# Earlier transposition of the first row half around each normalisation, with regrouped output-projection matmuls and weight-unit splitting

A Trainium2 kernel in raw Bass, reviewed for correctness before it was run.

## The reference

~~~python
import jax
import jax.numpy as jnp
from jax import lax
import numpy as np
D_MODEL = 1024
BATCH = 1
SEQ = 256
DEPTH = 2
N_HEADS = 16
HEAD_DIM = D_MODEL // N_HEADS
ROPE_DIM = HEAD_DIM // 4
ROPE_THETA = 500000.0
NSA_KV_HEADS = 4
NSA_GROUP = N_HEADS // NSA_KV_HEADS
CMP_BLOCK = 32
CMP_STRIDE = 16
CMP_HIDDEN = 256
SEL_BLOCK = 64
SEL_TOPK = 16
WINDOW = 512
NSA_Q_CHUNK = 128
NSA_Q_DIM = N_HEADS * HEAD_DIM
NSA_KV_DIM = NSA_KV_HEADS * HEAD_DIM
NSA_IN = NSA_Q_DIM + 6 * NSA_KV_DIM + 3 * N_HEADS
MOBA_BLOCK = 256
MOBA_TOPK = 3
MOBA_Q_CHUNK = 64
D_FF = -(-8 * D_MODEL // (3 * 256)) * 256
ALPHA = (2 * DEPTH) ** 0.25
BETA = (8 * DEPTH) ** -0.25
N_NSA = (DEPTH + 1) // 2
N_MOBA = DEPTH // 2
LN_EPS = 1e-5
LARGE = 1e30
kernel_name = 'hybrid_nsa_moba_deepnorm'
def rope_partial(x, pos):
    inv = ROPE_THETA ** (-jnp.arange(0, ROPE_DIM, 2, dtype=jnp.float32) / ROPE_DIM)
    ang = pos.astype(jnp.float32)[..., None] * inv
    cos = jnp.cos(ang)[:, :, None, :]
    sin = jnp.sin(ang)[:, :, None, :]
    xr = x[..., :ROPE_DIM].astype(jnp.float32)
    x1, x2 = xr[..., :ROPE_DIM // 2], xr[..., ROPE_DIM // 2:]
    rot = jnp.concatenate([x1 * cos - x2 * sin, x2 * cos + x1 * sin], axis=-1).astype(x.dtype)
    return jnp.concatenate([rot, x[..., ROPE_DIM:]], axis=-1)
def masked_softmax(s, mask):
    return jax.nn.softmax(jnp.where(mask, s, -LARGE), axis=-1)
def layer_norm(x, g, b):
    xf = x.astype(jnp.float32)
    mu = jnp.mean(xf, axis=-1, keepdims=True)
    var = jnp.mean(jnp.square(xf - mu), axis=-1, keepdims=True)
    y = (xf - mu) * lax.rsqrt(var + LN_EPS)
    return (y * g + b).astype(x.dtype)
def compress(k, pos_emb, w1, w2):
    B, S, G, hd = k.shape
    n_cmp = (S - CMP_BLOCK) // CMP_STRIDE + 1
    idx = jnp.arange(n_cmp)[:, None] * CMP_STRIDE + jnp.arange(CMP_BLOCK)[None, :]
    blocks = k[:, idx] + pos_emb[None, None, :, None, :]
    blocks = blocks.transpose(0, 3, 1, 2, 4).reshape(B, G, n_cmp, CMP_BLOCK * hd)
    return jax.nn.gelu(blocks @ w1) @ w2
def nsa_mixer(h, pos, w_in, w_o, ck_pos, ck_w1, ck_w2, cv_pos, cv_w1, cv_w2):
    B, S, _ = h.shape
    G, R, hd, CH = NSA_KV_HEADS, NSA_GROUP, HEAD_DIM, NSA_Q_CHUNK
    proj = h @ w_in
    q = rope_partial(proj[..., :NSA_Q_DIM].reshape(B, S, N_HEADS, hd), pos).reshape(B, S, G, R, hd)
    kv = proj[..., NSA_Q_DIM:NSA_Q_DIM + 6 * NSA_KV_DIM].reshape(B, S, 6, G, hd)
    gates = jax.nn.sigmoid(proj[..., NSA_Q_DIM + 6 * NSA_KV_DIM:].astype(jnp.float32)).reshape(B, S, G, R, 3)
    k_cmp = rope_partial(kv[:, :, 0], pos)
    v_cmp = kv[:, :, 1]
    k_sel = rope_partial(kv[:, :, 2], pos)
    v_sel = kv[:, :, 3]
    k_win = rope_partial(kv[:, :, 4], pos)
    v_win = kv[:, :, 5]
    kc = compress(k_cmp, ck_pos, ck_w1, ck_w2)
    vc = compress(v_cmp, cv_pos, cv_w1, cv_w2)
    n_cmp = kc.shape[2]
    cmp_start = jnp.arange(n_cmp) * CMP_STRIDE
    cmp_end = cmp_start + CMP_BLOCK - 1
    n_sel = S // SEL_BLOCK
    n_top = min(SEL_TOPK, n_sel)
    sel_ids = jnp.arange(n_sel)
    sel_start = sel_ids * SEL_BLOCK
    lo = jnp.maximum(cmp_start[:, None], sel_start[None, :])
    hi = jnp.minimum(cmp_end[:, None], sel_start[None, :] + SEL_BLOCK - 1)
    overlap = jnp.clip(hi - lo + 1, 0, None).astype(jnp.float32) / CMP_STRIDE
    ks_blk = k_sel.reshape(B, n_sel, SEL_BLOCK, G, hd).transpose(0, 3, 1, 2, 4)
    vs_blk = v_sel.reshape(B, n_sel, SEL_BLOCK, G, hd).transpose(0, 3, 1, 2, 4)
    kw_pad = jnp.pad(k_win, ((0, 0), (WINDOW, 0), (0, 0), (0, 0)))
    vw_pad = jnp.pad(v_win, ((0, 0), (WINDOW, 0), (0, 0), (0, 0)))
    scale = HEAD_DIM ** -0.5
    b_ix = jnp.arange(B)[:, None, None, None]
    g_ix = jnp.arange(G)[None, :, None, None]
    def step(c):
        qs = c * CH
        tq = qs + jnp.arange(CH)
        qc = lax.dynamic_slice_in_dim(q, qs, CH, axis=1)
        gc = lax.dynamic_slice_in_dim(gates, qs, CH, axis=1)
        s = jnp.einsum('bqgrd,bgnd->bgrqn', qc, kc).astype(jnp.float32) * scale
        m = cmp_end[None, :] <= tq[:, None]
        p_cmp = masked_softmax(s, m) * jnp.any(m, axis=-1)[:, None]
        o_cmp = jnp.einsum('bgrqn,bgnd->bqgrd', p_cmp.astype(vc.dtype), vc)
        imp = jnp.einsum('bgrqn,nj->bgqj', p_cmp, overlap)
        blk = tq // SEL_BLOCK
        causal = sel_start[None, :] <= tq[:, None]
        forced = (sel_ids[None, :] == 0) | (sel_ids[None, :] == blk[:, None]) | (sel_ids[None, :] == blk[:, None] - 1)
        score = jnp.where(forced, LARGE, jnp.where(causal, imp, -LARGE))
        _, sel = lax.top_k(score, n_top)
        kg = ks_blk[b_ix, g_ix, sel].reshape(B, G, CH, n_top * SEL_BLOCK, hd)
        vg = vs_blk[b_ix, g_ix, sel].reshape(B, G, CH, n_top * SEL_BLOCK, hd)
        kpos = sel[..., None] * SEL_BLOCK + jnp.arange(SEL_BLOCK)
        msel = (kpos <= tq[:, None, None]).reshape(B, G, 1, CH, n_top * SEL_BLOCK)
        s = jnp.einsum('bqgrd,bgqkd->bgrqk', qc, kg).astype(jnp.float32) * scale
        p = masked_softmax(s, msel)
        o_sel = jnp.einsum('bgrqk,bgqkd->bqgrd', p.astype(vg.dtype), vg)
        kwc = lax.dynamic_slice_in_dim(kw_pad, qs, CH + WINDOW, axis=1)
        vwc = lax.dynamic_slice_in_dim(vw_pad, qs, CH + WINDOW, axis=1)
        kpos_w = qs - WINDOW + jnp.arange(CH + WINDOW)
        dist = tq[:, None] - kpos_w[None, :]
        mw = (kpos_w[None, :] >= 0) & (dist >= 0) & (dist < WINDOW)
        s = jnp.einsum('bqgrd,bkgd->bgrqk', qc, kwc).astype(jnp.float32) * scale
        p = masked_softmax(s, mw)
        o_win = jnp.einsum('bgrqk,bkgd->bqgrd', p.astype(vwc.dtype), vwc)
        o = gc[..., 0:1] * o_cmp + gc[..., 1:2] * o_sel + gc[..., 2:3] * o_win
        return o.reshape(B, CH, NSA_Q_DIM).astype(h.dtype)
    out = lax.map(step, jnp.arange(S // CH))
    out = out.transpose(1, 0, 2, 3).reshape(B, S, NSA_Q_DIM)
    return out @ w_o
def moba_mixer(h, pos, w_in, w_o):
    B, S, _ = h.shape
    H, hd, CH, BLK = N_HEADS, HEAD_DIM, MOBA_Q_CHUNK, MOBA_BLOCK
    proj = h @ w_in
    q = rope_partial(proj[..., :D_MODEL].reshape(B, S, H, hd), pos)
    k = rope_partial(proj[..., D_MODEL:2 * D_MODEL].reshape(B, S, H, hd), pos)
    v = proj[..., 2 * D_MODEL:].reshape(B, S, H, hd)
    n_blk = -(-S // BLK)
    pad = n_blk * BLK - S
    kb = jnp.pad(k, ((0, 0), (0, pad), (0, 0), (0, 0))).reshape(B, n_blk, BLK, H, hd).transpose(0, 3, 1, 2, 4)
    vb = jnp.pad(v, ((0, 0), (0, pad), (0, 0), (0, 0))).reshape(B, n_blk, BLK, H, hd).transpose(0, 3, 1, 2, 4)
    kmean = jnp.mean(kb.astype(jnp.float32), axis=3)
    k_eff = min(MOBA_TOPK, max(n_blk - 1, 1))
    scale = HEAD_DIM ** -0.5
    b_ix = jnp.arange(B)[:, None, None, None]
    h_ix = jnp.arange(H)[None, :, None, None]
    blk_ids = jnp.arange(n_blk)
    def step(c):
        qs = c * CH
        tq = qs + jnp.arange(CH)
        cur = qs // BLK
        qc = lax.dynamic_slice_in_dim(q, qs, CH, axis=1)
        gate = jnp.einsum('bqhd,bhnd->bhqn', qc.astype(jnp.float32), kmean)
        gate = jnp.where(blk_ids < cur, gate, -LARGE)
        _, sel = lax.top_k(gate, k_eff)
        valid = sel < cur
        kg = kb[b_ix, h_ix, sel].reshape(B, H, CH, k_eff * BLK, hd)
        vg = vb[b_ix, h_ix, sel].reshape(B, H, CH, k_eff * BLK, hd)
        msel = jnp.broadcast_to(valid[..., None], valid.shape + (BLK,)).reshape(B, H, CH, k_eff * BLK)
        k_own = lax.dynamic_index_in_dim(kb, cur, axis=2, keepdims=False)
        v_own = lax.dynamic_index_in_dim(vb, cur, axis=2, keepdims=False)
        own_pos = cur * BLK + jnp.arange(BLK)
        mown = jnp.broadcast_to(own_pos[None, :] <= tq[:, None], (B, H, CH, BLK))
        s_sel = jnp.einsum('bqhd,bhqkd->bhqk', qc, kg).astype(jnp.float32) * scale
        s_own = jnp.einsum('bqhd,bhkd->bhqk', qc, k_own).astype(jnp.float32) * scale
        p = masked_softmax(jnp.concatenate([s_sel, s_own], axis=-1), jnp.concatenate([msel, mown], axis=-1))
        p = p.astype(vg.dtype)
        o = (jnp.einsum('bhqk,bhqkd->bqhd', p[..., :k_eff * BLK], vg)
             + jnp.einsum('bhqk,bhkd->bqhd', p[..., k_eff * BLK:], v_own))
        return o.reshape(B, CH, D_MODEL).astype(h.dtype)
    out = lax.map(step, jnp.arange(S // CH))
    out = out.transpose(1, 0, 2, 3).reshape(B, S, D_MODEL)
    return out @ w_o
def swiglu(h, wg, wu, wd):
    return (jax.nn.silu(h @ wg) * (h @ wu)) @ wd
def setup_inputs(seed: int = 0) -> dict:
    key = jax.random.key(seed)
    ks = jax.random.split(key, 20)
    def nrm(k, shape, s):
        return jax.random.normal(k, shape, jnp.float32) * s
    x = nrm(ks[0], (BATCH, SEQ, D_MODEL), 1.0)
    positions = jnp.broadcast_to(jnp.arange(SEQ, dtype=jnp.int32)[None, :], (BATCH, SEQ))
    nsa_col = np.ones((NSA_IN,), np.float32)
    for m in (1, 3, 5):
        s0 = NSA_Q_DIM + m * NSA_KV_DIM
        nsa_col[s0:s0 + NSA_KV_DIM] = BETA
    nsa_w_in = nrm(ks[1], (N_NSA, D_MODEL, NSA_IN), D_MODEL ** -0.5) * jnp.asarray(nsa_col)
    nsa_w_o = nrm(ks[2], (N_NSA, NSA_Q_DIM, D_MODEL), BETA * NSA_Q_DIM ** -0.5)
    nsa_ck_pos = nrm(ks[3], (N_NSA, CMP_BLOCK, HEAD_DIM), 0.02)
    nsa_ck_w1 = nrm(ks[4], (N_NSA, CMP_BLOCK * HEAD_DIM, CMP_HIDDEN), (CMP_BLOCK * HEAD_DIM) ** -0.5)
    nsa_ck_w2 = nrm(ks[5], (N_NSA, CMP_HIDDEN, HEAD_DIM), CMP_HIDDEN ** -0.5)
    nsa_cv_pos = nrm(ks[6], (N_NSA, CMP_BLOCK, HEAD_DIM), 0.02)
    nsa_cv_w1 = nrm(ks[7], (N_NSA, CMP_BLOCK * HEAD_DIM, CMP_HIDDEN), (CMP_BLOCK * HEAD_DIM) ** -0.5)
    nsa_cv_w2 = nrm(ks[8], (N_NSA, CMP_HIDDEN, HEAD_DIM), CMP_HIDDEN ** -0.5)
    moba_col = np.ones((3 * D_MODEL,), np.float32)
    moba_col[2 * D_MODEL:] = BETA
    moba_w_in = nrm(ks[9], (N_MOBA, D_MODEL, 3 * D_MODEL), D_MODEL ** -0.5) * jnp.asarray(moba_col)
    moba_w_o = nrm(ks[10], (N_MOBA, D_MODEL, D_MODEL), BETA * D_MODEL ** -0.5)
    ffn_wg = nrm(ks[11], (DEPTH, D_MODEL, D_FF), D_MODEL ** -0.5)
    ffn_wu = nrm(ks[12], (DEPTH, D_MODEL, D_FF), D_MODEL ** -0.5)
    ffn_wd = nrm(ks[13], (DEPTH, D_FF, D_MODEL), BETA * D_FF ** -0.5)
    ln1_g = 1.0 + nrm(ks[14], (DEPTH, D_MODEL), 0.02)
    ln1_b = nrm(ks[15], (DEPTH, D_MODEL), 0.02)
    ln2_g = 1.0 + nrm(ks[16], (DEPTH, D_MODEL), 0.02)
    ln2_b = nrm(ks[17], (DEPTH, D_MODEL), 0.02)
    return {'x': x, 'positions': positions,
            'nsa_w_in': nsa_w_in, 'nsa_w_o': nsa_w_o,
            'nsa_ck_pos': nsa_ck_pos, 'nsa_ck_w1': nsa_ck_w1, 'nsa_ck_w2': nsa_ck_w2,
            'nsa_cv_pos': nsa_cv_pos, 'nsa_cv_w1': nsa_cv_w1, 'nsa_cv_w2': nsa_cv_w2,
            'moba_w_in': moba_w_in, 'moba_w_o': moba_w_o,
            'ffn_wg': ffn_wg, 'ffn_wu': ffn_wu, 'ffn_wd': ffn_wd,
            'ln1_g': ln1_g, 'ln1_b': ln1_b, 'ln2_g': ln2_g, 'ln2_b': ln2_b}
def reference(x, positions, nsa_w_in, nsa_w_o, nsa_ck_pos, nsa_ck_w1, nsa_ck_w2,
              nsa_cv_pos, nsa_cv_w1, nsa_cv_w2, moba_w_in, moba_w_o,
              ffn_wg, ffn_wu, ffn_wd, ln1_g, ln1_b, ln2_g, ln2_b):
    for i in range(DEPTH):
        j = i // 2
        if i % 2 == 0:
            a = nsa_mixer(x, positions, nsa_w_in[j], nsa_w_o[j], nsa_ck_pos[j], nsa_ck_w1[j],
                          nsa_ck_w2[j], nsa_cv_pos[j], nsa_cv_w1[j], nsa_cv_w2[j])
        else:
            a = moba_mixer(x, positions, moba_w_in[j], moba_w_o[j])
        x = layer_norm(ALPHA * x + a, ln1_g[i], ln1_b[i])
        f = swiglu(x, ffn_wg[i], ffn_wu[i], ffn_wd[i])
        x = layer_norm(ALPHA * x + f, ln2_g[i], ln2_b[i])
    return x
_drawn_inputs = setup_inputs
def setup_inputs(seed=0):
    import zlib
    import numpy as np
    out = dict(_drawn_inputs(seed))
    spreads = {}
    factors = {'nsa_ck_pos': 32.116, 'nsa_ck_w1': 5.706, 'nsa_ck_w2': 5.522, 'nsa_cv_pos': 28.62}
    for name, (base, spread) in spreads.items():
        noise = np.random.default_rng([zlib.crc32(name.encode()), seed]).standard_normal(out[name].shape)
        drawn = base * np.exp(spread * noise) if base else spread * noise
        out[name] = jnp.asarray(drawn.astype(out[name].dtype))
    for name, factor in factors.items():
        out[name] = (out[name] * factor).astype(out[name].dtype)
    return out
~~~

## The kernel before

This version passed the check below.

Parts that the change does not touch are left out, as marked.

~~~python
import math
from contextlib import ExitStack
import numpy as np
import concourse.bass as bass
from concourse import mybir
S = 256
D = 1024
HD = 64
NH = 16
KV = 4
HALF = 2
P = 128
KT = D // P
FF = 2816
FC = 256
NFC = FF // FC
CB = 32
CS = 16
NCMP = (S - CB) // CS + 1
HID = 256
ROPE = HD // 4
THETA = 500000.0
ALPHA = (2 * 2) ** 0.25
EPS = 1e-5
SCALE = HD ** -0.5
NEG = -1e30
UNIT = 2048
SLOTS = 3
NSA_CHUNKS = 5
MOBA_CHUNKS = 6
U_NSA = 0
U_WO0 = U_NSA + 2 * NSA_CHUNKS
U_FF0 = U_WO0 + 4
U_MOBA = U_FF0 + 3 * NFC
U_WO1 = U_MOBA + 2 * MOBA_CHUNKS
U_FF1 = U_WO1 + 4
UNITS = U_FF1 + 3 * NFC
NSA_JOBS = 16
MOBA_JOBS = 8
JOBS = NSA_JOBS + MOBA_JOBS
def build(nc, x_rows, x_cols, stream, w_gates, w1, w2, cpos, positions, norms, out):
# ... lines 42 to 45 left out
    ALU = mybir.AluOpType
    ACT = mybir.ActivationFunctionType
    AX = mybir.AxisListType
    with ExitStack() as ctx:
        def sb(name, shape, dt=f32):
            return ctx.enter_context(nc.sbuf_tensor(name, shape, dt))
        def sem(name):
            return ctx.enter_context(nc.semaphore(name))
# ... lines 54 to 113 left out
        ps = ctx.enter_context(nc.psum_tensor("ps", [P, 8, 512], f32))
# ... lines 115 to 172 left out
        SMALL = 6
# ... lines 174 to 181 left out
        NSA = dict(jobs=NSA_JOBS, job=nsa_job, j0=0, a0=A_X)
        MOBA = dict(jobs=MOBA_JOBS, job=moba_job, j0=NSA_JOBS, a0=A_N1)
        MOBA_BANKS = [0, 2, 0, 2, 6, 6]
        SUM_BANK = [0, 4, 0, 4]
# ... lines 186 to 199 left out
        def _(sp):
# ... lines 201 to 205 left out
            with sp.Fori(1, UNITS // SLOTS) as t:
                for s in range(SLOTS):
                    sp.wait_ge(lo_ready, (t - 1) * SLOTS + s + 1)
                    unit = stream[bass.ds(t * SLOTS + s, 1), :, :].rearrange("a p n -> (a p) n")
                    sp.dma_start(raw[:, s, :], unit).then_inc(raw_in[s], 16)
            for part in range(4):
                sp.wait_ge(x_ready, 12 + part + 1)
                half, at = part // 2, slice(512 * (part % 2), 512 * (part % 2 + 1))
                sp.dma_start(out[half, :, at], x[:, half, at]).then_inc(stored, 16)
            sp.wait_ge(stored, 16 * 4)
        @block.gpsimd
        def _(gp):
# ... lines 218 to 255 left out
            def roots(l):
# ... lines 257 to 262 left out
                if l < 3:
                    gp.wait_ge(x_ready, 4 * (l + 1))
                    load_gain(l + 1)
            load_gain(0)
# ... lines 267 to 275 left out
        def _(act):
# ... lines 277 to 285 left out
            def round_unit(s, arrived, used):
                act.wait_ge(raw_in[s], arrived)
                if used is not None:
                    act.wait_ge(w_used, used)
                copy(w_hi[:, s, :], raw[:, s, :]).then_inc(hi_ready, 1)
            def round_to(end):
                for u in range(units[0], end):
                    round_unit(u % SLOTS, 16 * (u // SLOTS + 1), u - SLOTS + 1 if u >= SLOTS else None)
# ... lines 294 to 299 left out
            def copy_set(k):
                act.wait_ge(turned, k + 1)
                if k == Q0:
                    act.wait_ge(consts, 2)
                copy(set_target(k, 0, HD), (win_ps if k == KW else set_ps)[0:HD]).then_inc(set_a, 1)
            def x_hi(half):
                act.wait_ge(xT_in[half], 16)
# ... lines 307 to 317 left out
            round_to(4)
            act.wait_ge(w_used, 2)
            copy(rows[:, 0, :, :], ps[:, 0:2, :]).then_inc(evac, 1)
            round_to(5)
            act.wait_ge(evac, 1)
            act.wait_ge(a_lo_ready, A_X)
            write_twice(0, 4, 8)
            act.wait_ge(roped, 1)
            write_twice(0, 0, 4).then_inc(twice_ready, 1)
            round_to(6)
            act.wait_ge(w_used, 4)
            copy(rows[:, 1, :, :], ps[:, 2:4, :], SCALE).then_inc(evac, 1)
            round_to(8)
            act.wait_ge(w_used, 6)
            copy(rows[:, 0, :, :], ps[:, 0:2, :], SCALE).then_inc(evac, 1)
            copy_set(Q0)
            round_to(9)
            act.wait_ge(hid_done, 1)
            for kv in range(2):
# ... lines 337 to 341 left out
            last.then_inc(hid_ready, 1)
            round_to(10)
            act.wait_ge(w_used, 8)
            copy(rows[:, 1, :, :], ps[:, 2:4, :]).then_inc(evac, 1)
            copy_set(Q1)
# ... lines 347 to 349 left out
            nc.scalar.activation(gates[:, :, :, :].rearrange("p h n c -> p h (n c)"),
                                 ps[:, 0, 0:96].rearrange("p (h n) -> p h n", h=HALF),
                                 ACT.Sigmoid).then_inc(gates_ready, 1)
            round_to(11)
            act.wait_ge(s_cmp_ready, 1)
            nc.scalar.activation(e_cmp[:, :, :, :], e_cmp[:, :, :, :], ACT.Exp).then_inc(e_cmp_ready, 1)
            round_to(12)
            act.wait_ge(e_cmpT_done, 1)
            copy(e_cmpT, ps[:, 0, :].rearrange("p (b h r) -> p b h r", b=2, h=HALF)).then_inc(e_cmpT_ready, 1)
            copy_set(KS)
            copy_set(KW)
            act.dma_start(x[:, :, :], x_rows).then_inc(x_in, 16)
            round_to(U_WO0 + 2)
            def attend(jobs, job, j0, a0, evacuate_values):
                def exp(i):
                    b = i % 2
# ... lines 366 to 381 left out
                exp(0)
                exp(1)
                evacuate_values()
                for i in range(jobs):
                    act.wait_ge(pT_done, j0 + i + 1)
                    if i >= 2:
                        act.wait_ge(pv_done, j0 + i - 1)
                    copy(probsT[:, i % 2, 0:512], ps[:, 4, :]).then_inc(pT_ready_a, 1)
                    if i >= 2 and job(i - 2)[4]:
                        outputs_hi(i - 2)
                    if i + 2 < jobs:
                        exp(i + 2)
                for i in range(jobs - 2, jobs):
                    if job(i)[4]:
                        outputs_hi(i)
            def norm_hi(l):
                for half in range(HALF):
                    for part in range(2):
                        act.wait_ge(xT_done, 4 * l + 2 * half + part + 1)
                        copy(a_hi[:, half, 4 * part:4 * part + 4, :],
                             ps[:, 4 - SUM_BANK[l] + 2 * half + part, :].rearrange("p (k r) -> p k r", k=4)
                             ).then_inc(a_hi_ready, 1)
            def ffn(u0, c0):
                last_chunk = NFC - 1
                def silu_of(c, whole):
                    act.wait_ge(w_used, whole)
                    nc.scalar.activation(silu[:, :, :], ps[:, 0:2, 0:FC], ACT.Silu).then_inc(silu_ready, 1)
                def hidden_hi(c):
                    act.wait_ge(hT_done, c0 + c + 1)
                    copy(last_hi[:, :, :, :] if c is last_chunk else h_hi[:, :, :, :], hT_ps).then_inc(h_hi_ready, 1)
                def round_in(c, j):
                    round_unit((u0 + j) % SLOTS, ((u0 + j) // SLOTS + 1) * 16 + c * 16, 3 * c + (u0 + j - 2))
                silu_of(0, u0 + 2)
                round_to(u0 + 4)
                hidden_hi(0)
                round_to(u0 + 5)
                with act.Fori(1, NFC - 1) as c:
                    round_in(c, 2)
# ... lines 420 to 424 left out
                c = last_chunk
                round_to(u0 + 3 * c + 3)
                silu_of(c, u0 + 3 * c + 1)
                round_to(min(UNITS, u0 + 3 * c + 4))
                hidden_hi(c)
                round_to(min(UNITS, u0 + 3 * c + 5))
            def nsa_values():
                act.wait_ge(w_used, U_WO0)
                act.wait_ge(v_zero, 1)
                copy(values[:, :, 0:1024].rearrange("p h (n t d) -> p h n t d", t=2, d=HD)[:, :, :, 1, :],
                     ps[:, 6:8, :].rearrange("p h (n d) -> p h n d", d=HD)).then_inc(evac, 1)
            def moba_values(n):
                act.wait_ge(w_used, U_MOBA + 2 * (4 + n) + 2)
                tiles = values[:, :, 768 * n:768 * (n + 1)].rearrange("p h (t c) -> p h t c", c=192)
                sums_of = ps[:, 6:8, :].rearrange("p h (t j d) -> p h t j d", j=2, d=HD)
                for j in range(2):
                    last = copy(tiles[:, :, :, 128 * j:128 * j + HD], sums_of[:, :, :, j, :])
                last.then_inc(evac, 1)
            attend(**NSA, evacuate_values=nsa_values)
            round_to(U_FF0 + 3)
            norm_hi(0)
            ffn(U_FF0, 0)
            round_to(U_MOBA + 3)
            norm_hi(1)
            for n in range(MOBA_CHUNKS - 1):
                if 2 <= n:
                    copy_set(MQ0 + n - 2)
                round_to(min(U_MOBA + 2 * n + 4, U_WO1 + 2))
                act.wait_ge(w_used, U_MOBA + 2 * n + 2)
                b = n % 2
                if n in (2, 3):
                    act.wait_ge(turned, MQ0 + n - 1)
                if n < 4:
                    copy(rows[:, b, :, :], ps[:, 2 * b:2 * b + 2, :], SCALE if n < 2 else 1.0).then_inc(evac, 1)
                else:
                    act.wait_ge(v_zero, 2)
                    moba_values(0)
                round_to(min(U_MOBA + 2 * n + 5, U_WO1 + 2))
            copy_set(MK1)
            round_to(U_WO1 + 2)
            attend(**MOBA, evacuate_values=lambda: moba_values(1))
            round_to(U_FF1 + 3)
            norm_hi(2)
            ffn(U_FF1, NFC)
        @block.vector
        def _(dve):
            steps = [0]
            units = [0]
            def link(ins):
                steps[0] += 1
                ins.then_inc(v_step, 1)
                dve.wait_ge(v_step, steps[0])
            def step(ins):
                steps[0] += 1
                ins.then_inc(v_step, 1)
                return steps[0]
            def minus(dst, a, b):
                return nc.vector.tensor_tensor(dst, a, b, ALU.subtract)
            def rest_of_unit(s, rounded):
                dve.wait_ge(hi_ready, rounded)
                minus(w_lo[:, s, :], raw[:, s, :], w_hi[:, s, :].bitcast(f32)).then_inc(lo_ready, 1)
            def rest_to(end):
                for u in range(units[0], end):
                    rest_of_unit(u % SLOTS, u + 1)
# ... lines 489 to 500 left out
            def copy_set(k):
                dve.wait_ge(turned, k + 1)
                nc.vector.tensor_copy(set_target(k, HD, P), (win_ps if k == KW else set_ps)[HD:P]).then_inc(set_v, 1)
            def x_lo(half):
                dve.wait_ge(a_hi_ready, half + 1)
                minus(a_lo[:, half, :, :].rearrange("p k r -> p (k r)"), x_cols_raw[:, half, :],
                      a_hi[:, half, :, :].rearrange("p k r -> p (k r)").bitcast(f32)).then_inc(a_lo_ready, 1)
            x_lo(0)
            rest_to(2)
            x_lo(1)
            dve.wait_ge(small_in, 16 * SMALL)
# ... lines 512 to 517 left out
            ROUND = 1.5 * 2.0 ** 23
            link(nc.vector.tensor_scalar(ang[:, 1], ang[:, 1], ROUND, None, ALU.add))
            link(nc.vector.tensor_scalar(ang[:, 1], ang[:, 1], ROUND, None, ALU.subtract))
            C1 = 6.28125
            C2 = float(np.floor((2 * math.pi - C1) * 2 ** 20) / 2 ** 20)
# ... lines 523 to 526 left out
            LIMIT = 3.1415925
            nc.vector.tensor_scalar(ang[:, 1], ang[:, 0], LIMIT, -LIMIT, ALU.min, ALU.max).then_inc(angles_ready, 1)
            rest_to(3)
            dve.wait_ge(wg_hi_ready, 1)
            minus(wg_lo[:, :, :], wg_raw[:, :, :], wg_hi[:, :, :].bitcast(f32)).then_inc(wg_lo_ready, 1)
            dve.wait_ge(sincos_ready, 1)
            nc.vector.tensor_copy(cos2[:, :, 0:8], ang[:, 2, :, 8:16])
            nc.vector.tensor_copy(cos2[:, :, 8:16], ang[:, 2, :, 8:16])
            nc.vector.tensor_scalar(sin2[:, :, 0:8], ang[:, 2, :, 0:8], -1.0, None, ALU.mult)
            link(nc.vector.tensor_copy(sin2[:, :, 8:16], ang[:, 2, :, 0:8]))
            rest_to(4)
            rotate(0, 1, 1, KV)
            rest_to(6)
            rotate(1, 2, 2, 8)
            for kv, k in ((0, KC), (1, VC)):
# ... lines 542 to 591 left out
            rest_to(12)
            def attend(jobs, job, j0, a0):
                def row_maxima(i):
                    b = i % 2
# ... lines 596 to 602 left out
                def scale_probs(i):
# ... lines 604 to 609 left out
                    for half in range(HALF):
                        keys = P * (half + 1)
                        for h in range(2):
                            at = slice(2 * P * half + h * keys, 2 * P * half + (h + 1) * keys)
                            last = nc.vector.tensor_scalar(probs[:, i % 2, at], probs[:, i % 2, at],
                                                           coef[:, j0 + i, half, h:h + 1], None, ALU.mult)
                    last.then_inc(p_scaled, 1)
                def outputs_lo(i):
                    t = job(i)[0]
                    dve.wait_ge(a_hi_ready, a0 + t + 1)
                    minus(a_lo[:, :, t, :], out_ps(t), a_hi[:, :, t, :].bitcast(f32)).then_inc(a_lo_ready, 1)
                row_maxima(0)
                row_maxima(1)
                scale_probs(0)
                for i in range(jobs):
# ... lines 625 to 630 left out
                    if i + 1 < jobs:
                        scale_probs(i + 1)
                    if i >= 2 and job(i - 2)[4]:
                        outputs_lo(i - 2)
                for i in range(jobs - 2, jobs):
                    if job(i)[4]:
                        outputs_lo(i)
            def norm(l, u, a0):
                def quarter_sums(half, part):
                    if half == 1 and (part == 1 or l % 2 == 0):
                        dve.wait_ge(w_used, u - 1 + part)
                    else:
                        dve.wait_ge(sums_done, 5 * (l // 2) + 2 * (l % 2) + 2 * half + part + 1)
                def add_residual(half, part):
                    at = slice(512 * part, 512 * (part + 1))
                    quarter_sums(half, part)
                    return step(nc.vector.scalar_tensor_tensor(x[:, half, at], x[:, half, at], ALPHA,
                                                               ps[:, SUM_BANK[l] + 2 * half + part, :], ALU.mult, ALU.add))
                def statistics(half):
                    for part in range(2):
# ... lines 651 to 655 left out
                def finish(half):
# ... lines 657 to 662 left out
                    for part in range(2):
                        at = slice(512 * part, 512 * (part + 1))
                        nc.vector.scalar_tensor_tensor(x[:, half, at], x[:, half, at], rstd[:, l, half:half + 1],
                                                       gain[:, 1, at], ALU.mult, ALU.add).then_inc(x_ready, 1)
                def columns_lo(half, part):
                    dve.wait_ge(a_hi_ready, a0 + 2 * half + part + 1)
                    minus(a_lo[:, half, 4 * part:4 * part + 4, :],
                          ps[:, 4 - SUM_BANK[l] + 2 * half + part, :].rearrange("p (k r) -> p k r", k=4),
                          a_hi[:, half, 4 * part:4 * part + 4, :].bitcast(f32)).then_inc(a_lo_ready, 1)
                dve.wait_ge(gain_in, 32 * (l + 1))
                if l == 0:
                    dve.wait_ge(x_in, 16)
                statistics(0)
                finish(0)
                if l < 3:
                    columns_lo(0, 0)
                    rest_to(u + 2)
                    columns_lo(0, 1)
                statistics(1)
                finish(1)
                if l < 3:
                    columns_lo(1, 0)
                    columns_lo(1, 1)
            def ffn(u0, c0):
                last_chunk = NFC - 1
                def hidden(c):
                    dve.wait_ge(silu_ready, c0 + c + 1)
                    nc.vector.tensor_tensor(h_rows[:, :, :], silu[:, :, :], ps[:, 0:2, FC:2 * FC],
                                            ALU.mult).then_inc(h_ready, 1)
                def hidden_lo(c):
                    dve.wait_ge(h_hi_ready, c0 + c + 1)
                    hi, lo = (last_hi[:, :, :, :], last_lo[:, :, :, :]) if c is last_chunk else (h_hi[:, :, :, :], h_lo[:, :, :, :])
                    minus(lo, hT_ps, hi.bitcast(f32)).then_inc(h_lo_ready, 1)
                def rest_in(c, j):
                    rest_of_unit((u0 + j) % SLOTS, 3 * c + (u0 + j + 1))
                hidden(0)
                rest_to(u0 + 4)
                hidden_lo(0)
                rest_to(u0 + 5)
                with dve.Fori(1, NFC - 1) as c:
                    rest_in(c, 2)
                    hidden(c)
                    rest_in(c, 3)
                    hidden_lo(c)
                    rest_in(c, 4)
                units[0] = u0 + 3 * (NFC - 1) + 2
                c = last_chunk
                rest_to(u0 + 3 * c + 3)
                hidden(c)
                rest_to(min(UNITS, u0 + 3 * c + 4))
                hidden_lo(c)
            attend(**NSA)
            rest_to(U_FF0 + 1)
            norm(0, U_FF0, A_O0)
            rest_to(U_FF0 + 3)
            ffn(U_FF0, 0)
            rest_to(U_MOBA + 1)
            norm(1, U_MOBA, A_N0)
            rest_to(U_MOBA + 3)
            for n in range(MOBA_CHUNKS - 1):
                if 2 <= n:
                    copy_set(MQ0 + n - 2)
                rest_to(min(U_MOBA + 2 * n + 4, U_WO1 + 2))
                if n < 4:
                    rotate(n % 2, NSA_CHUNKS + n + 1, NSA_CHUNKS - 1 + n + 1, 8)
                rest_to(min(U_MOBA + 2 * n + 5, U_WO1 + 2))
            copy_set(MK1)
            rest_to(U_WO1 + 2)
            attend(**MOBA)
            rest_to(U_FF1 + 1)
            norm(2, U_FF1, A_O1)
            rest_to(U_FF1 + 3)
            ffn(U_FF1, NFC)
            norm(3, UNITS, None)
        @block.tensor
        def _(pe):
            def product(dst, hi, lo, m_hi, m_lo, start, stop):
                nc.tensor.matmul(dst, hi, m_hi, start=start, stop=False)
                nc.tensor.matmul(dst, hi, m_lo, start=False, stop=False)
                return nc.tensor.matmul(dst, lo, m_hi, start=False, stop=stop)
            def rows_by_weights(u, unit, half, bank):
                s = u % SLOTS
                for k in range(4):
                    at = slice(512 * k, 512 * (k + 1))
                    kt = 4 * unit + k
                    last = product(ps[:, bank, :], a_hi[:, half, kt, :], a_lo[:, half, kt, :],
                                   w_hi[:, s, at], w_lo[:, s, at], start=kt == 0, stop=kt == KT - 1)
                return last
            def chunk(u, banks, count=None, last_use=True):
                for unit in range(2):
                    pe.wait_ge(lo_ready, (u if count is None else count) + unit + 1)
                    for half in range(HALF):
                        last = rows_by_weights(u + unit, unit, half, banks[half])
                    last.then_inc(w_used, 1)
            def half_chunk(u, unit):
                pe.wait_ge(lo_ready, u + unit + 1)
                for half in range(HALF):
                    last = rows_by_weights(u + unit, unit, half, 6 + half)
                last.then_inc(w_used, 1)
            def first_chunk(u, ready, l):
                for half in range(HALF):
                    if l is not None:
                        for part in range(2):
                            pe.wait_ge(x_ready, 4 * l + 2 * half + part + 1)
                            for k in range(4 * part, 4 * part + 4):
                                at = 512 * (4 - SUM_BANK[l]) + 1024 * half + P * k
                                last = nc.tensor.transpose(acc_flat[:, at:at + P], x[:, half, P * k:P * (k + 1)], ident[:, :])
                            last.then_inc(xT_done, 1)
                    for unit in range(2):
                        if l is None:
                            pe.wait_ge(a_lo_ready, half + 1)
                        else:
                            pe.wait_ge(a_lo_ready, ready + 2 * half + unit + 1)
                        pe.wait_ge(lo_ready, u + unit + 1)
                        last = rows_by_weights(u + unit, unit, half, half)
                        if half == 1:
                            last.then_inc(w_used, 1)
            def set_free(k):
                if k > Q0:
                    pe.wait_ge(set_a, k - 2)
                pe.wait_ge(set_v, k)
            def turn_rows(k, b):
                for t in range(4):
                    for half in range(HALF):
                        last = nc.tensor.transpose(set_ps[:, t, P * half:P * (half + 1)],
                                                   rows[:, b, half, P * t:P * (t + 1)], ident[:, :])
                last.then_inc(turned, 1)
            def turn_twice(g0, dst):
                for g in range(KV):
                    for half in range(HALF):
                        last = nc.tensor.transpose(dst[:, g, P * half:P * (half + 1)],
                                                   twice[:, half, g0 + g, :, :].rearrange("p t d -> p (t d)"), ident[:, :])
                last.then_inc(turned, 1)
            first_chunk(0, 0, None)
            chunk(2, (2, 3))
            pe.wait_ge(consts, 1)
# ... lines 799 to 807 left out
            for kv in range(2):
                for m in range(2):
                    at = (2 * kv + m) * 64
                    for j in range(CS):
                        last = nc.tensor.matmul(ps[:, 6, at:at + KV * NCMP], w1_sb[:, kv, j, P * m:P * (m + 1)],
                                                blocks[:, kv, j, :, :].rearrange("p g n -> p (g n)"),
                                                start=j == 0, stop=j == CS - 1)
# ... lines 815 to 822 left out
            for m in range(2):
                nc.tensor.matmul(ps[:, 1, 0:64], w2k_sb[:, m, :, :].rearrange("p t d -> p (t d)"),
                                 hidT[:, 0, m, :, :].rearrange("p g n -> p (g n)"), start=m == 0, stop=m == 1)
            for hb in range(2):
                for m in range(2):
                    last = nc.tensor.matmul(ps[:, 1, 64 * (hb + 1):64 * (hb + 2)], hid_rep[:, m, hb, :], w2v_sb[:, m, :],
                                            start=m == 0, stop=m == 1)
            last.then_inc(kv_cmp_done, 1)
# ... lines 831 to 839 left out
            for half in range(HALF):
                for t in range(8):
                    at = 256 * half + 32 * t
                    last = nc.tensor.matmul(ps[:, 1, at:at + 32], qT[:, t, P * half:P * (half + 1)],
                                            kcz[:, t // 2, :, :].rearrange("p t n -> p (t n)"), start=True, stop=True)
            last.then_inc(s_cmp_done, 1)
# ... lines 846 to 859 left out
            def scores(job, j0, i):
# ... lines 861 to 864 left out
                for half in range(HALF):
                    keys = P * (half + 1)
                    dst = ps[:, 2 - 2 * half + b, 0:2 * keys]
                    nc.tensor.matmul(dst, qT[:, q, P * half:P * (half + 1)], kz[:, k, :, 0:keys],
                                     start=True, stop=False)
                    last = nc.tensor.matmul(dst.rearrange("p (h k) -> p h k", h=2)[:, :, keys - P:keys],
                                            ident_b[:, :], causal[:, :, :], start=False, stop=True)
                last.then_inc(s_ready, 1)
            def turn_probs(i_all):
# ... lines 874 to 878 left out
                for h in range(2):
                    for half in range(HALF):
                        at = 256 * half + h * P * (half + 1)
                        nc.tensor.transpose(acc_flat[:, 2048 + P * (2 * h + half):2048 + P * (2 * h + half + 1)],
                                            probs[:, b, at:at + P], ident[:, :])
                for h in range(2):
                    at = 256 + h * S + P
                    last = nc.tensor.transpose(acc_flat[:, 2560 + P * h:2560 + P * (h + 1)], probs[:, b, at:at + P], ident[:, :])
                last.then_inc(pT_done, 1)
            def weigh_values(job, j0, i, a0):
                t, _, cols, first, last_one = job(i)
                b = i % 2
                pe.wait_ge(pT_ready_a, j0 + i + 1)
                pe.wait_ge(pT_ready_v, j0 + i + 1)
                if t >= 2 and first:
                    pe.wait_ge(a_lo_ready, a0 + t - 1)
                dst = ps[:, 6 + t % 2, 0:S]
                if j0 == 0 and first:
                    nc.tensor.matmul(dst, vcz[:, t // 4, 2 * (t % 4):2 * (t % 4) + 2, :].rearrange("p n d -> p (n d)"),
                                     e_cmpT[:, t // 4, :, :].rearrange("p h r -> p (h r)"), start=True, stop=False)
                for h in range(2):
                    c = slice(cols[h], cols[h] + P)
                    nc.tensor.matmul(dst, values[:, 0, c], probsT[:, b, S * h:S * (h + 1)],
                                     start=j0 > 0 and h == 0, stop=False)
                    last = nc.tensor.matmul(dst[:, P:S], values[:, 1, c], probsT[:, b, 512 + P * h:512 + P * (h + 1)],
                                            start=False, stop=last_one and h == 1)
                last.then_inc(pv_done, 1)
            def attend(jobs, job, j0, a0, u):
                for i in range(jobs):
                    if i + 2 < jobs:
                        scores(job, j0, i + 2)
                    else:
                        if i == jobs - 2:
                            pe.wait_ge(lo_ready, u + 1)
                            pe.wait_ge(a_lo_ready, a0 + 4)
                            pe.wait_ge(p_ready, j0 + jobs)
                        half = i - (jobs - 2)
                        last = rows_by_weights(u, 0, half, 2 * half)
                        if half == 1:
                            last.then_inc(w_used, 1)
                    turn_probs(j0 + i)
                    if i == 1:
                        pe.wait_ge(evac, NSA_CHUNKS + (MOBA_CHUNKS if j0 > 0 else 0))
                        if j0 == 0:
                            pe.wait_ge(e_cmpT_ready, 1)
                    if i >= 1:
                        weigh_values(job, j0, i - 1, a0)
                weigh_values(job, j0, jobs - 1, a0)
            def output_weights(u, a0):
                pe.wait_ge(lo_ready, u + 2)
                for half in range(HALF):
                    last = rows_by_weights(u + 1, 0, half, 2 * half + 1)
                last.then_inc(w_used, 1)
                pe.wait_ge(a_lo_ready, a0 + 8)
                for half in range(HALF):
                    for c in range(2):
                        pe.wait_ge(lo_ready, u + c + 3)
                        last = rows_by_weights(u + 2 + c, 1, half, 2 * half + c)
                        last.then_inc(w_used if half == 1 else sums_done, 1)
            def ffn(u0, c0, ready, l):
                def down_part(s, half, k, hi, lo, start, stop, c):
                    at = slice(1024 * k + 512 * c, 1024 * k + 512 * (c + 1))
                    return product(ps[:, 4 + 2 * half + c, :], hi[:, half, k, :], lo[:, half, k, :],
                                   w_hi[:, s, at], w_lo[:, s, at], start=start, stop=stop)
                def down(s, start):
                    for half in range(HALF):
                        for k in range(2):
                            for c in range(2):
                                last = down_part(s, half, k, h_hi, h_lo, start and k == 0, False, c)
                    last.then_inc(w_used, 1)
                def turn_hidden(c):
                    pe.wait_ge(h_ready, c0 + c + 1)
                    for half in range(HALF):
                        for t in range(2):
                            last = nc.tensor.transpose(hT_ps[:, half, t, :], h_rows[:, half, P * t:P * (t + 1)], ident[:, :])
                    last.then_inc(hT_done, 1)
                def step(c, start=False):
                    chunk(u0 + 2, (0, 1), count=3 * c + (u0 - 1))
                    pe.wait_ge(h_lo_ready, c0 + c)
                    pe.wait_ge(lo_ready, 3 * c + (u0 + 2))
                    down((u0 + 1) % SLOTS, start)
                    turn_hidden(c)
# ... lines 961 to 968 left out
                pe.wait_ge(h_lo_ready, c0 + c)
                pe.wait_ge(lo_ready, u0 + 3 * c + 2)
                for cols in range(2):
                    down_part(s_before, 0, 0, h_hi, h_lo, False, False, cols)
                turn_hidden(c)
                for cols in range(2):
                    down_part(s_before, 0, 1, h_hi, h_lo, False, False, cols)
                pe.wait_ge(h_lo_ready, c0 + NFC)
                pe.wait_ge(lo_ready, u0 + 3 * NFC)
                for cols in range(2):
                    for k in range(2):
                        last = down_part(s_last, 0, k, last_hi, last_lo, False, k == 1, cols)
                    last.then_inc(sums_done, 1)
                for k in range(2):
                    for cols in range(2):
                        last = down_part(s_before, 1, k, h_hi, h_lo, False, False, cols)
                last.then_inc(w_used, 1)
                for cols in range(2):
                    for k in range(2):
                        last = down_part(s_last, 1, k, last_hi, last_lo, False, k == 1, cols)
                    last.then_inc(sums_done if cols == 0 else w_used, 1)
            pe.wait_ge(e_cmpT_ready, 1)
            pe.wait_ge(set_a, KW - 1)
            pe.wait_ge(set_v, KW + 1)
            scores(nsa_job, 0, 0)
            scores(nsa_job, 0, 1)
            half_chunk(8, 1)
            attend(**NSA, u=U_WO0)
            output_weights(U_WO0, A_X)
            ffn(U_FF0, 0, A_O0, 0)
            for n in range(MOBA_CHUNKS - 1):
                if n == 0:
                    first_chunk(U_MOBA, A_N0, 1)
                else:
                    if n >= 2:
                        pe.wait_ge(evac, NSA_CHUNKS + n - 1)
                    b = MOBA_BANKS[n]
                    chunk(U_MOBA + 2 * n, (b, b + 1))
                if 1 <= n:
                    pe.wait_ge(roped, NSA_CHUNKS - 1 + n)
                    set_free(MQ0 + n - 1)
                    turn_rows(MQ0 + n - 1, (n - 1) % 2)
            scores(moba_job, NSA_JOBS, 0)
            scores(moba_job, NSA_JOBS, 1)
            pe.wait_ge(evac, NSA_CHUNKS + 5)
            chunk(U_MOBA + 2 * 5, (6, 7))
            set_free(MK1 + 1)
            attend(**MOBA, u=U_WO1)
            output_weights(U_WO1, A_N1)
            ffn(U_FF1, NFC, A_O1, 2)
def _unit(block):
    return block.reshape(-1, P, block.shape[-1]).transpose(1, 0, 2).reshape(P, -1)
def _columns(w, lo, hi):
    return [_unit(w[512 * i:512 * (i + 1), lo:hi]) for i in range(2)]
def _output(w):
    cols = [_columns(w, 512 * c, 512 * (c + 1)) for c in range(2)]
    return [cols[c][tiles] for tiles in range(2) for c in range(2)]
def _network(wg, wu, wd):
    units = []
    for c in range(NFC):
        at = slice(FC * c, FC * (c + 1))
        units += _columns(np.concatenate([wg[:, at], wu[:, at]], axis=1), 0, 2 * FC)
        if c > 0:
            units.append(_unit(wd[FC * (c - 1):FC * c]))
    units.append(_unit(wd[FC * (NFC - 1):]))
    return units
def kernel(x, positions, nsa_w_in, nsa_w_o, nsa_ck_pos, nsa_ck_w1, nsa_ck_w2, nsa_cv_pos, nsa_cv_w1, nsa_cv_w2,
           moba_w_in, moba_w_o, ffn_wg, ffn_wu, ffn_wd, ln1_g, ln1_b, ln2_g, ln2_b):
    import concourse.bacc as bacc
    from concourse.bass_utils import run_bass_kernel_spmd
    a = {k: np.asarray(v) for k, v in locals().items() if k not in ("bacc", "run_bass_kernel_spmd")}
    w_in, w_moba = a["nsa_w_in"][0], a["moba_w_in"][0]
    kv = NH * HD
# ... lines 1042 to 1068 left out
    for name, value in arrays.items():
        arrays[name] = np.ascontiguousarray(value)
        ins[name] = nc.dram_tensor(name, arrays[name].shape, mybir.dt.from_np(arrays[name].dtype),
                                   kind="ExternalInput").ap()
    out = nc.dram_tensor("out", [HALF, P, D], mybir.dt.float32, kind="ExternalOutput").ap()
# ... lines 1074 to 1078 left out
~~~

## The change

The change shortens the tensor engine's idle time around the first three layer norms. The output projection now finishes all of row half 0 before half 1, so the vector engine can normalise half 0 while the tensor engine works on half 1. The transposes of the normalised half 0 move into a new helper `turn_x`, issued just before the last matmul group of the preceding projection or feed-forward network. Weight rounding on the scalar and vector engines is divided so that no engine waits for a weight unit whose slot is released later than the work it should overlap.

~~~diff
--- before.py
+++ after.py
@@ -393,15 +393,18 @@
                         exp(i + 2)
                 for i in range(jobs - 2, jobs):
                     if job(i)[4]:
                         outputs_hi(i)
-            def norm_hi(l):
+            def norm_hi(l, u):
+                round_to(u + 2)
                 for half in range(HALF):
                     for part in range(2):
                         act.wait_ge(xT_done, 4 * l + 2 * half + part + 1)
                         copy(a_hi[:, half, 4 * part:4 * part + 4, :],
                              ps[:, 4 - SUM_BANK[l] + 2 * half + part, :].rearrange("p (k r) -> p k r", k=4)
                              ).then_inc(a_hi_ready, 1)
+                    if half == 0:
+                        round_to(u + 3)
             def ffn(u0, c0):
                 last_chunk = NFC - 1
                 def silu_of(c, whole):
                     act.wait_ge(w_used, whole)
@@ -440,13 +443,11 @@
                 for j in range(2):
                     last = copy(tiles[:, :, :, 128 * j:128 * j + HD], sums_of[:, :, :, j, :])
                 last.then_inc(evac, 1)
             attend(**NSA, evacuate_values=nsa_values)
-            round_to(U_FF0 + 3)
-            norm_hi(0)
+            norm_hi(0, U_FF0)
             ffn(U_FF0, 0)
-            round_to(U_MOBA + 3)
-            norm_hi(1)
+            norm_hi(1, U_MOBA)
             for n in range(MOBA_CHUNKS - 1):
                 if 2 <= n:
                     copy_set(MQ0 + n - 2)
                 round_to(min(U_MOBA + 2 * n + 4, U_WO1 + 2))
@@ -462,10 +463,9 @@
                 round_to(min(U_MOBA + 2 * n + 5, U_WO1 + 2))
             copy_set(MK1)
             round_to(U_WO1 + 2)
             attend(**MOBA, evacuate_values=lambda: moba_values(1))
-            round_to(U_FF1 + 3)
-            norm_hi(2)
+            norm_hi(2, U_FF1)
             ffn(U_FF1, NFC)
         @block.vector
         def _(dve):
             steps = [0]
@@ -674,8 +674,9 @@
                     dve.wait_ge(x_in, 16)
                 statistics(0)
                 finish(0)
                 if l < 3:
+                    rest_to(u + 1 if l % 2 == 0 else u + 2)
                     columns_lo(0, 0)
                     rest_to(u + 2)
                     columns_lo(0, 1)
                 statistics(1)
@@ -711,9 +712,9 @@
                 hidden(c)
                 rest_to(min(UNITS, u0 + 3 * c + 4))
                 hidden_lo(c)
             attend(**NSA)
-            rest_to(U_FF0 + 1)
+            rest_to(U_FF0)
             norm(0, U_FF0, A_O0)
             rest_to(U_FF0 + 3)
             ffn(U_FF0, 0)
             rest_to(U_MOBA + 1)
@@ -728,9 +729,9 @@
                 rest_to(min(U_MOBA + 2 * n + 5, U_WO1 + 2))
             copy_set(MK1)
             rest_to(U_WO1 + 2)
             attend(**MOBA)
-            rest_to(U_FF1 + 1)
+            rest_to(U_FF1)
             norm(2, U_FF1, A_O1)
             rest_to(U_FF1 + 3)
             ffn(U_FF1, NFC)
             norm(3, UNITS, None)
@@ -758,17 +759,19 @@
                 pe.wait_ge(lo_ready, u + unit + 1)
                 for half in range(HALF):
                     last = rows_by_weights(u + unit, unit, half, 6 + half)
                 last.then_inc(w_used, 1)
+            def turn_x(l, half):
+                for part in range(2):
+                    pe.wait_ge(x_ready, 4 * l + 2 * half + part + 1)
+                    for k in range(4 * part, 4 * part + 4):
+                        at = 512 * (4 - SUM_BANK[l]) + 1024 * half + P * k
+                        last = nc.tensor.transpose(acc_flat[:, at:at + P], x[:, half, P * k:P * (k + 1)], ident[:, :])
+                    last.then_inc(xT_done, 1)
             def first_chunk(u, ready, l):
                 for half in range(HALF):
-                    if l is not None:
-                        for part in range(2):
-                            pe.wait_ge(x_ready, 4 * l + 2 * half + part + 1)
-                            for k in range(4 * part, 4 * part + 4):
-                                at = 512 * (4 - SUM_BANK[l]) + 1024 * half + P * k
-                                last = nc.tensor.transpose(acc_flat[:, at:at + P], x[:, half, P * k:P * (k + 1)], ident[:, :])
-                            last.then_inc(xT_done, 1)
+                    if l is not None and half == 1:
+                        turn_x(l, half)
                     for unit in range(2):
                         if l is None:
                             pe.wait_ge(a_lo_ready, half + 1)
                         else:
@@ -923,19 +926,21 @@
                             pe.wait_ge(e_cmpT_ready, 1)
                     if i >= 1:
                         weigh_values(job, j0, i - 1, a0)
                 weigh_values(job, j0, jobs - 1, a0)
-            def output_weights(u, a0):
-                pe.wait_ge(lo_ready, u + 2)
+            def output_weights(u, a0, l):
                 for half in range(HALF):
-                    last = rows_by_weights(u + 1, 0, half, 2 * half + 1)
-                last.then_inc(w_used, 1)
-                pe.wait_ge(a_lo_ready, a0 + 8)
-                for half in range(HALF):
-                    for c in range(2):
-                        pe.wait_ge(lo_ready, u + c + 3)
-                        last = rows_by_weights(u + 2 + c, 1, half, 2 * half + c)
-                        last.then_inc(w_used if half == 1 else sums_done, 1)
+                    for unit, tiles, c in ((1, 0, 1), (2, 1, 0), (3, 1, 1)):
+                        pe.wait_ge(lo_ready, u + unit + 1)
+                        if unit == 2:
+                            pe.wait_ge(a_lo_ready, a0 + 8)
+                        if unit == 3 and half == 1:
+                            turn_x(l, 0)
+                        last = rows_by_weights(u + unit, tiles, half, 2 * half + c)
+                        if half == 1:
+                            last.then_inc(w_used, 1)
+                        elif unit > 1:
+                            last.then_inc(sums_done, 1)
             def ffn(u0, c0, ready, l):
                 def down_part(s, half, k, hi, lo, start, stop, c):
                     at = slice(1024 * k + 512 * c, 1024 * k + 512 * (c + 1))
                     return product(ps[:, 4 + 2 * half + c, :], hi[:, half, k, :], lo[:, half, k, :],
@@ -983,8 +988,10 @@
                     for cols in range(2):
                         last = down_part(s_before, 1, k, h_hi, h_lo, False, False, cols)
                 last.then_inc(w_used, 1)
                 for cols in range(2):
+                    if cols == 1 and l + 1 < 3:
+                        turn_x(l + 1, 0)
                     for k in range(2):
                         last = down_part(s_last, 1, k, last_hi, last_lo, False, k == 1, cols)
                     last.then_inc(sums_done if cols == 0 else w_used, 1)
             pe.wait_ge(e_cmpT_ready, 1)
@@ -993,9 +1000,9 @@
             scores(nsa_job, 0, 0)
             scores(nsa_job, 0, 1)
             half_chunk(8, 1)
             attend(**NSA, u=U_WO0)
-            output_weights(U_WO0, A_X)
+            output_weights(U_WO0, A_X, 0)
             ffn(U_FF0, 0, A_O0, 0)
             for n in range(MOBA_CHUNKS - 1):
                 if n == 0:
                     first_chunk(U_MOBA, A_N0, 1)
@@ -1013,9 +1020,9 @@
             pe.wait_ge(evac, NSA_CHUNKS + 5)
             chunk(U_MOBA + 2 * 5, (6, 7))
             set_free(MK1 + 1)
             attend(**MOBA, u=U_WO1)
-            output_weights(U_WO1, A_N1)
+            output_weights(U_WO1, A_N1, 2)
             ffn(U_FF1, NFC, A_O1, 2)
 def _unit(block):
     return block.reshape(-1, P, block.shape[-1]).transpose(1, 0, 2).reshape(P, -1)
 def _columns(w, lo, hi):
~~~

## The check

The check is the build for the chip, then a run in the instruction-level simulator with its race detector on. The run must end, and the outputs must be finite and agree with the reference within bounds. The ways it can end:

A. it passes
B. a data race: two accesses to the same memory (SBUF, PSUM or DRAM) that nothing orders, a PSUM bank conflict among them
C. a semaphore race: a wait that different increments can meet, or an increment or clear that is not ordered with a wait and can change what the wait sees
D. deadlock or hang: instructions wait on each other for ever, whether the build finds the cycle, the simulator stops, or the run times out
E. NaN or inf turns up in an output or on the way
F. wrong values: finite, but they differ from the reference by more than the check allows
G. a read of memory that was never written or still holds another tile's data, or an access out of bounds
H. the build refuses the kernel: no space, an operand or instruction that the hardware rules do not allow, or a check of the builder such as low-precision accumulation
I. the chip stops the program with an error

## The review, before the run

Constants: `U_WO0`=10, `U_FF0`=14, `U_MOBA`=47, `U_WO1`=59, `U_FF1`=63, three weight slots.

**Deadlock around `output_weights`, the largest risk.** Half 0 now holds units 11, 12 and 13 before any is released.
- They occupy slots 2, 0 and 1. Rounding unit 13 needs `w_used` 11, which `attend` posts after unit 10.
- The vector engine now runs only `rest_to(U_FF0)`, which is units 12 and 13. `lo_ready` reaches 14, all that PE needs.
- Half 0 posts `sums_done` 1 and 2. Half 1 posts `w_used` 12 and 13, then `turn_x(0, 0)` waits for `x_ready` 1 and 2.
- `finish(0)` posts those after `statistics(0)`, which needs only `sums_done` 1 and 2. Its visible waits do not need `w_used` 14.
- ACT's `round_to(u + 2)` rounds units 14 and 15, needing `w_used` 12 and 13, both posted before the transposes. Unit 16 needs 14 and sits behind `if half == 0`, after the half 0 copies.
- DVE's `rest_to(u + 1 ...)` needs `hi_ready` 15, and the second `rest_to(u + 2)` needs 16. Both are available.
- SP loads unit 16 once `lo_ready` is 14.

The l=2 case is the same with u=59 and `sums_done` 6 and 7.

**Deadlock at the end of the first `ffn`.** `turn_x(1, 0)` precedes the last group.
- `sums_done` 3 and 4 come from half 0, so `x_ready` 5 and 6 can be posted.
- ACT has rounded unit 48 by the end of its `ffn` with `w_used` 46, posted after `s_before`. DVE's `rest_to(49)` is therefore satisfiable.
- Unit 49 needs 47, posted after the last group; ACT waits for it only after half 0.
- `statistics(1)` needs `sums_done` 5 and `w_used` 47. PE reaches both without needing them itself.

**Counts.** `turn_x(·, 0)` runs for l=0, 1 and 2 exactly once: two `output_weights` calls and one `ffn`, with `l + 1 < 3` excluding the second. `first_chunk` keeps half 1, so `xT_done` still rises by four per norm in order. `sums_done` remains 2+3 per pair. `w_used` is still one per unit in unit order. `quarter_sums` waits for 13 and 14, which still mean banks 2 and 3 complete.

**PSUM.**
- For l=0 and 2 the transposes enter banks 4 and 5 while sums occupy 0–3. Probability transposes there were drained: `weigh_values` waits for both `pT_ready_a` and `pT_ready_v`.
- For l=1 they enter banks 0 and 1. `silu` and `hidden` have read these before `h_ready`, and `x_ready` 5 follows in DVE order.
- Each part fills one whole bank, so ACT reads bank 4 while PE writes bank 5.
- The open group is in bank 3 or 7. The Trainium skill's PSUM page limits a starting matmul's clearing to its own bank, so that partial sum survives.
- `first_chunk` writes bank 0 only after `a_lo_ready` `ready + 1`, as before.

**SBUF reuse.** ACT overwrites `a_hi[:, 0]` after `xT_done`, while PE may still read `a_hi[:, 1]` for unit 13. The halves are disjoint, and all half 0 reads precede the transposes in PE order. DVE's `a_lo[:, 0]` follows `a_hi_ready`. Slots 2 and 0 are rewritten only after `w_used` 12 and 13.

**Least trust.** At l=1 `a_hi[:, 0]` and `a_lo[:, 0]` are written while PE still reads `last_hi[:, 1]` and `last_lo[:, 1]`. This would race if those buffers were views of `a_hi` and `a_lo`; their allocation is not shown. They are indexed in full like `h_hi` (`last_hi[:, :, :, :]`), which does not settle it. The hidden gpsimd lines are the other unknown: a wait there for `w_used` 14 before `roots(0)` would hang, but nothing visible suggests one.

**Numerics and build.** Each bank keeps its accumulation order, kt 0–3 then 4–7, so values are unchanged. There are no new shapes, dtypes or allocations. `round_to` and `rest_to` are never called with a smaller end than already reached.

Chances: A 90%, B 4%, C 1%, D 3%, E 0.5%, F 0.5%, G 0.5%, H 0.4%, I 0.1%.

Forecast: A.

## The result

The version passed the check.

## An earlier try

An earlier version of this change deadlocked:

~~~text
DeadlockException: Deadlock detected!
simulate(): machine quiescent with 17 timeline(s) still parked — deadlock:
  core 0 I-1146: parked on SemWait { wait: SyncWait { sync_type: semaphore, id: 152, ant_name: Some("sums_done"), wait_mode: sem_ge_imm, wait_value: Some(1), wait_reg: None }, receive_overhead_ns: 7 }
  core 0 I-1148: parked on DeviceAcquire { device: Engine { engine: DVE, component: WAIT_STAGE }, role: OTHER, parts: DeviceParts { mask: 65535, mode: 0 } }
  core 0 I-1150: parked on DeviceAcquire { device: Engine { engine: DVE, component: WAIT_STAGE }, role: OTHER, parts: DeviceParts { mask: 65535, mode: 0 } }
  core 0 I-1152: parked on DeviceAcquire { device: Engine { engine: DVE, component: WAIT_STAGE }, role: OTHER, parts: DeviceParts { mask: 65535, mode: 0 } }
  core 0 I-1154: parked on DeviceAcquire { device: Engine { engine: DVE, component: WAIT_STAGE }, role: OTHER, parts: DeviceParts { mask: 65535, mode: 0 } }
  core 0 I-1156: parked on DeviceAcquire { device: Engine { engine: DVE, component: WAIT_STAGE }, role: OTHER, parts: DeviceParts { mask: 65535, mode: 0 } }
[cut]
~~~

From that version to this one:

~~~diff
--- before.py
+++ after.py
@@ -707,34 +707,36 @@
                     hidden_lo(c)
                     rest_in(c, 4)
                 units[0] = u0 + 3 * (NFC - 1) + 2
                 c = last_chunk
                 rest_to(u0 + 3 * c + 3)
                 hidden(c)
                 rest_to(min(UNITS, u0 + 3 * c + 4))
                 hidden_lo(c)
             attend(**NSA)
+            rest_to(U_FF0)
             norm(0, U_FF0, A_O0)
             rest_to(U_FF0 + 3)
             ffn(U_FF0, 0)
             rest_to(U_MOBA + 1)
             norm(1, U_MOBA, A_N0)
             rest_to(U_MOBA + 3)
             for n in range(MOBA_CHUNKS - 1):
                 if 2 <= n:
                     copy_set(MQ0 + n - 2)
                 rest_to(min(U_MOBA + 2 * n + 4, U_WO1 + 2))
                 if n < 4:
                     rotate(n % 2, NSA_CHUNKS + n + 1, NSA_CHUNKS - 1 + n + 1, 8)
                 rest_to(min(U_MOBA + 2 * n + 5, U_WO1 + 2))
             copy_set(MK1)
             rest_to(U_WO1 + 2)
             attend(**MOBA)
+            rest_to(U_FF1)
             norm(2, U_FF1, A_O1)
             rest_to(U_FF1 + 3)
             ffn(U_FF1, NFC)
             norm(3, UNITS, None)
         @block.tensor
         def _(pe):
             def product(dst, hi, lo, m_hi, m_lo, start, stop):
                 nc.tensor.matmul(dst, hi, m_hi, start=start, stop=False)
                 nc.tensor.matmul(dst, hi, m_lo, start=False, stop=False)
~~~

## Why

The regrouping makes the vector engine (DVE) wait on PE earlier and makes PE wait on DVE earlier. It holds because, at each such wait in the code shown, what the other engine needs from the waiting one stands earlier in the waiting engine's code order. The earlier try shows one side of this failing.

**DVE before its first `sums_done` wait (the decisive place).**
- With `U_WO0` = 10, the visible `rest_to(12)` ahead of `attend` covers units 0 to 11, so `lo_ready` is 12.
- In `output_weights`, half 0 now takes units 11, 12 and 13. Before each it runs `pe.wait_ge(lo_ready, u + unit + 1)`, that is 12, 13 and 14. `sums_done` 1 follows unit 12 and `sums_done` 2 follows unit 13.
- In the earlier try nothing stood between `attend(**NSA)` and `norm(0, U_FF0, A_O0)`. DVE reached `quarter_sums(0, 0)`, which waits for `sums_done` 1. PE stood at unit 12 of half 0, waiting for `lo_ready` 13. The line that posts 13 is `rest_to(u + 1 if l % 2 == 0 else u + 2)`, behind `finish(0)` in DVE order, so behind DVE's own wait.
- The printed log fits: a wait on `sums_done` with value 1, which `quarter_sums` forms only for l=0, half 0, part 0, and others parked at DVE's `WAIT_STAGE`. The log is cut, so PE's side comes from the code.
- `rest_to(U_FF0)` finishes units 12 and 13 first, so `lo_ready` is 14. Only this line and its twin `rest_to(U_FF1)` differ between the two versions.

**How wide that window is (by counting, not run).**
- An end of 13 would leave `sums_done` 2 unmet.
- Ends of 15 and 16 need `w_used` 12 and 13. Half 1 posts both before `turn_x(l, 0)`, so they only delay the norm.
- An end of 17 needs unit 16, hence `w_used` 14. PE posts that after `turn_x(0, 0)`, which waits for `x_ready` 1 from the DVE `finish(0)` still to come. That closes a cycle.

**PE at `turn_x(l, 0)`.** For l=0, `x_ready` 1 and 2 come from `finish(0)`. It sits behind `sums_done` 1 and 2, both posted by half 0 earlier in PE order. In the first `ffn`, half 0 posts `sums_done` 3 and 4 before `turn_x(l + 1, 0)`.

**Weight slots.** ACT's `round_to(u + 2)` runs up to unit 15 for l=0. Units 12 and 13 need `w_used` 10 and 11, posted by the end of `attend`; units 14 and 15 need `w_used` 12 and 13, both posted before the transposes. Unit 16 is rounded after the half 0 copies. For l=1, unit 48 needs `w_used` 46, posted after `s_before`. A slot is overwritten only after the `w_used` of the unit that held it.

**PSUM.** For l=0 and 2 the transposes write banks 4 and 5 while the open sum is in bank 3. For l=1 they write banks 0 and 1 while the open sum is in bank 7. The Trainium skill's page "PSUM — Partial Sum Buffer" says a starting matmul clears written-bits only in its own bank, so the partial sum keeps accumulating. A transpose placed in bank 3 or 7 would have spoiled it. Each output-projection bank still takes kt 0–3 and then 4–7.

**`a_hi` and `a_lo`.** ACT overwrites half 0 only after `xT_done`. All half 0 products precede those transposes in PE order, and the group still to run reads half 1.

**Not settled.** No run shown leaves out the `rest_to(U_FF1)` line alone: the earlier run stopped at the first norm, and for the need of that line at l=2 only the same counting speaks. The left-out gpsimd lines and the allocation of `last_hi` were not seen. The pass shows only that nothing in them stalled or raced in this run. No timings are printed, so the intended saving is unmeasured.

## On a chip

No chip run and no timing is shown, so whether the earlier transposes really overlap the norm is open; nothing shown supports a figure. That an open sum in bank 3 or 7 survives transposes into other banks rests on the PSUM skill page's trn2 measurements. That engines stay out of each other's banks rests on the code's waits and the race detector's pass.

## The review in hindsight

The forecast was right. The step that decided it is "the vector engine now runs only `rest_to(U_FF0)`, which is units 12 and 13. `lo_ready` reaches 14, all that PE needs." The earlier try confirms that this was the place to count: without that line DVE stopped at `sums_done` 1, because `lo_ready` 13 lay behind its own wait.

The review also placed both ends of the other possible cycle. PE's `turn_x(0, 0)` waits for `x_ready` 1 and 2, in the lines shown these need from PE only `sums_done` 1 and 2, and `w_used` 14 is asked for only after the half 0 copies. It kept the l=1 case separate, with `w_used` 46 and 47 on either side of the transposes.

Its least-trusted place, a possible overlap of `last_hi` with `a_hi`, was marked as resting on an allocation not shown and weighted low. The run reported no race there. No real flaw shows.

## What to carry to other kernels

When a change makes engine A wait earlier for engine B, list what B still needs from A, directly or through a third engine, before it can post that increment, and check that every such item precedes A's wait in A's own code order. Here two weight units left behind the wait were enough to deadlock. Do the same count in the other direction: work moved too far forward may need a slot that the other engine frees only after its own wait on you.
